# A change to a kernel

A Trainium2 kernel in Tile. Each change is traced through the code before it is run; then its result is given, and at the end why.

## The inputs

From the reference program:

~~~python
D_MODEL = 1024
BATCH = 1
SEQ = 1024
DEPTH = 2
D_MIX = D_MODEL
CONV_WIDTH = D_MIX // 4
CONV_GROUPS = 4
CONV_K = 31
MLA_HEADS = 8
MLA_NOPE = 64
MLA_ROPE = 32
MLA_QK = MLA_NOPE + MLA_ROPE
MLA_V = 64
MLA_WIDTH = MLA_HEADS * MLA_V
Q_LORA = 768
KV_LORA = 256
ROPE_THETA = 10000.0
Q_BLOCK = 128
SG_WIDTH = D_MIX - CONV_WIDTH - MLA_WIDTH
SG_HEADS = 4
SG_HEAD_DIM = SG_WIDTH // SG_HEADS
SG_CHUNK = 128
IN_SIZES = (CONV_WIDTH, CONV_WIDTH, CONV_WIDTH,
            Q_LORA, KV_LORA, MLA_ROPE, MLA_WIDTH,
            SG_WIDTH, SG_WIDTH, SG_WIDTH)
IN_COLS = 3 * CONV_WIDTH + Q_LORA + KV_LORA + MLA_ROPE + MLA_WIDTH + 3 * SG_WIDTH
EPS = 1e-6
kernel_name = 'hybrid_conv_mla_sgu_parallel_heads'
_drawn_inputs = setup_inputs
def setup_inputs(seed: int = 0) -> dict:
    key = jax.random.key(seed)
    ks = jax.random.split(key, 24)
    f32 = jnp.float32
    def nrm(k, shape, scale):
        return jax.random.normal(k, shape, f32) * scale
    def gain(k, shape):
        return 1.0 + 0.02 * jax.random.normal(k, shape, f32)
    L = DEPTH
    return {
        'x': jax.random.normal(ks[0], (BATCH, SEQ, D_MODEL), f32),
        'norm_g': gain(ks[1], (L, D_MODEL)),
        'w_in': nrm(ks[2], (L, D_MODEL, IN_COLS), D_MODEL ** -0.5),
        'conv_w': nrm(ks[3], (L, CONV_K, CONV_WIDTH), CONV_K ** -0.5),
        'conv_b': nrm(ks[4], (L, CONV_WIDTH), 0.01),
        'conv_ln_g': gain(ks[5], (L, CONV_WIDTH)),
        'conv_ln_b': nrm(ks[6], (L, CONV_WIDTH), 0.01),
        'conv_pw_w': nrm(ks[7], (L, CONV_WIDTH, CONV_WIDTH), CONV_WIDTH ** -0.5),
        'conv_pw_b': nrm(ks[8], (L, CONV_WIDTH), 0.01),
        'q_norm_g': gain(ks[9], (L, Q_LORA)),
        'w_uq': nrm(ks[10], (L, Q_LORA, MLA_HEADS * MLA_QK), Q_LORA ** -0.5),
        'kv_norm_g': gain(ks[11], (L, KV_LORA)),
        'w_ukv': nrm(ks[12], (L, KV_LORA, MLA_HEADS * (MLA_NOPE + MLA_V)), KV_LORA ** -0.5),
        'qk_q_g': gain(ks[13], (L, MLA_QK)),
        'qk_k_g': gain(ks[14], (L, MLA_QK)),
        'sg_ln_g': gain(ks[15], (L, SG_WIDTH)),
        'sg_ln_b': nrm(ks[16], (L, SG_WIDTH), 0.01),
        'sg_w': nrm(ks[17], (L, SG_HEADS, SG_CHUNK, SG_CHUNK), SG_CHUNK ** -0.5),
        'sg_b': 1.0 + nrm(ks[18], (L, SG_HEADS, SG_CHUNK), 0.1),
        'branch_norm_g': gain(ks[19], (L, D_MIX)),
        'w_out': nrm(ks[20], (L, D_MIX, D_MODEL), D_MIX ** -0.5),
    }
def setup_inputs(seed=0):
    import zlib
    import numpy as np
    out = dict(_drawn_inputs(seed))
    spreads = {}
    factors = {'conv_b': 5.094,
     'conv_ln_g': 4.318,
     'conv_ln_b': 8.0,
     'conv_pw_b': 5.572,
     'q_norm_g': 4.163,
     'qk_q_g': 4.172,
     'qk_k_g': 4.588,
     'sg_ln_g': 8.0,
     'sg_ln_b': 27.406,
     'branch_norm_g': 2.699}
    for name, (base, spread) in spreads.items():
        noise = np.random.default_rng([zlib.crc32(name.encode()), seed]).standard_normal(out[name].shape)
        drawn = base * np.exp(spread * noise) if base else spread * noise
        out[name] = __import__('jax').numpy.asarray(drawn.astype(out[name].dtype))
    for name, factor in factors.items():
        out[name] = (out[name] * factor).astype(out[name].dtype)
    return out
~~~

## The kernel

This version passes the check below. Parts that the changes do not touch are left out, as marked.

~~~python
import heapq
from contextlib import ExitStack
import numpy as np
import concourse.bass as bass
import concourse.tile as tile
from concourse import mybir
from concourse._compat import with_exitstack
F32 = mybir.dt.float32
F32R = mybir.dt.float32r
BF16 = mybir.dt.bfloat16
AF = mybir.ActivationFunctionType
ALU = mybir.AluOpType
AX = mybir.AxisListType
PSUM = bass.MemoryType.PSUM
DRAM = bass.MemoryType.DRAM
P = 128
S = 1024
D = 1024
NT = S // P
KC = D // P
L = 2
CW = 256
TAPS = 31
H = 8
NOPE = 64
ROPE = 32
DQK = NOPE + ROPE
DV = 64
MW = H * DV
QL = 768
KVL = 256
SW = 256
SH = 4
SD = SW // SH
EPS = 1e-6
MASKED = -1e30
C_A, C_GLU, C_ZC, C_CQ, C_CKV, C_KR, C_ZM, C_U, C_V, C_ZS = (
    0, 256, 512, 768, 1536, 1792, 1824, 2336, 2592, 2848)
UNITS = [
# ... lines 40 to 52 left out
PIECES = []
# ... lines 54 to 59 left out
PIECE_OFF = np.concatenate([[0], np.cumsum([k * n for _, k, n in PIECES])]).tolist()
W_TOT = PIECE_OFF[-1]
W_MAX = max(k * n for _, k, n in PIECES)
PC_CW, PC_CB, PC_LG, PC_LB, PC_SB, PC_QN, PC_KVN, PC_QG, PC_KG = (
    0, 62, 64, 66, 68, 72, 78, 80, 81)
PC_N = 82
PR_NG, PR_BG, PR_SLG, PR_SLB, PR_PB, PR_QR, PR_KR = (
    0, 1024, 2048, 2304, 2560, 2816, 2880)
PR_N = 2944
K_ID, K_MASK, K_CC, K_SS = 0, 128, 256, 512
K_N = 768
class Flow:
    def __init__(self):
        self.t = 0.0
        self.heap = []
        self.n = 0
        self.fill = []
        self.fill_t = 0.0
    def at(self, dt, fn):
        heapq.heappush(self.heap, (self.t + dt, self.n, fn))
        self.n += 1
    def step(self):
        while self.heap and self.heap[0][0] <= self.t:
            heapq.heappop(self.heap)[2]()
        while self.fill and self.fill_t <= self.t:
            dt, fn = self.fill.pop(0)
            self.fill_t += dt
            fn()
    def add_fill(self, dt, fns):
        if not self.fill:
            self.fill_t = max(self.fill_t, self.t)
        self.fill += [(dt, f) for f in fns]
    def drain(self):
        while self.heap or self.fill:
            if self.heap and (not self.fill or self.heap[0][0] <= self.fill_t):
                due, _, fn = heapq.heappop(self.heap)
                self.t = max(self.t, due)
                fn()
            else:
                self.t = max(self.t, self.fill_t)
                self.step()
@with_exitstack
def hybrid_trunk(ctx, tc, x, w, pc, pr, sgw, pww, cst, out):
    nc = tc.nc
    flow = Flow()
    def open_pool(name, side, bufs=1, **kw):
        cm = tc.tile_pool(name=name, bufs=bufs, side=side, reuse_waits="tile", **kw)
        return cm, cm.__enter__()
    def close_pool(cm):
        cm.__exit__(None, None, None)
    cp = ctx.enter_context(tc.tile_pool(name="cp", bufs=1, side="left"))
    wp = ctx.enter_context(tc.tile_pool(name="wp", bufs=1, side="left"))
    ps = ctx.enter_context(tc.tile_pool(name="ps", bufs=1, space=PSUM))
    dr = ctx.enter_context(tc.tile_pool(name="dr", bufs=1, space=DRAM))
    def bank(name):
        return ps.tile([P, 512], F32, tag="b1", bufs=4, name=name)
    def bank2(name):
        return ps.tile([P, 1024], F32, tag="b2", bufs=2, name=name)
    def mm(o, lhsT, rhs, start, stop):
        n, m = rhs.free_size(), lhsT.free_size()
        per = 4 if rhs.dtype == F32 else 1
        flow.t += max(per * n / 2400 + 0.0025, 0.107 * m / 128)
        nc.tensor.matmul(o, lhsT=lhsT, rhs=rhs, start=start, stop=stop)
    def mm3(o, lhs, rhs, start, stop):
        (lh, ll), (rh, rl) = lhs, rhs
        mm(o, lh, rh, start, False)
        mm(o, lh, rl, False, False)
        mm(o, ll, rh, False, stop)
    def tr(o, in_):
        flow.t += 0.109
        k = in_.shape[0]
        nc.tensor.transpose(out=o, in_=in_, identity=ident[:k, :k])
    def split(hi, lo, src):
        nc.scalar.copy(hi, src)
        nc.vector.tensor_tensor(out=lo, in0=src, in1=hi.bitcast(F32), op=ALU.subtract)
    def split_gain(hi, lo, src, gain):
        nc.scalar.activation(hi, src, AF.Identity, scale=gain)
        nc.vector.scalar_tensor_tensor(out=lo, in0=src, scalar=gain, in1=hi.bitcast(F32),
                                       op0=ALU.mult, op1=ALU.subtract)
    def rsqrt(out_, in_):
        nc.gpsimd.tensor_tensor(out=out_, in0=in_, in1=mhalf[:, :in_.shape[-1]], op=ALU.pow)
    def bc_mid(ap, n):
        return ap.unsqueeze(1).broadcast_to([ap.shape[0], n, ap.shape[-1]])
    def bc_last(ap, n):
        return ap.unsqueeze(2).broadcast_to([ap.shape[0], ap.shape[1], n])
    NP = len(PIECES)
    SLOTS, RAWS = 4, 2
    raws, parts = {}, {}
    def piece_dma(n):
        if n >= L * NP:
            return
        l, j = divmod(n, NP)
        _, k, nn = PIECES[j]
        sz = k * nn
        raws[n] = wp.tile([P, W_MAX], F32, tag="raw", bufs=RAWS, name=f"raw{n}")
        nc.sync.dma_start(raws[n][:, :sz], w[l, :, PIECE_OFF[j]:PIECE_OFF[j] + sz])
    def piece_split(n, eng=None, eng_hi=None):
        if n >= L * NP:
            return
        _, k, nn = PIECES[n % NP]
        sz = k * nn
        raw = raws.pop(n)
        wt = wp.tile([P, 2, W_MAX], F32R, tag="w", bufs=SLOTS, name=f"w{n}")
        if eng_hi:
            eng_hi.tensor_copy(wt[:, 0, :sz], raw[:, :sz])
        elif n % NP < 24:
            nc.scalar.copy(wt[:, 0, :sz], raw[:, :sz])
        else:
            nc.vector.tensor_copy(wt[:, 0, :sz], raw[:, :sz])
        (eng or nc.gpsimd).tensor_tensor(out=wt[:, 1, :sz], in0=raw[:, :sz],
                                         in1=wt[:, 0, :sz].bitcast(F32), op=ALU.subtract)
        parts[n] = [wt[:, s, :sz].rearrange("p (k n) -> p k n", n=nn) for s in (0, 1)]
        piece_dma(n + RAWS)
    WARM = 14
    VN_LAG = (18.0, 0.0)
    pending = []
    def next_split():
        if pending:
            n = pending.pop(0)
            name = PIECES[n % NP][0] if n < L * NP else ""
            fast = name in ("UQ0", "UQ1", "WO1", "V")
            piece_split(n, nc.vector if fast else None)
    def piece_done(n):
        pending.append(n + SLOTS)
        if PIECES[(n + SLOTS) % NP][0] != "WO0":
            flow.at(0.3, next_split)
    def late_splits():
        for n in list(pending):
            pending.pop(0)
            _, k, nn = PIECES[n % NP]
            sz = k * nn
            raw = raws.pop(n)
            wt = wp.tile([P, 2, W_MAX], F32R, tag="w", bufs=SLOTS, name=f"w{n}")
            nc.vector.tensor_copy(wt[:, 0, :sz], raw[:, :sz])
            yield
            for q in range(4):
# ... lines 196 to 198 left out
                if q == 3:
                    parts[n] = [wt[:, s, :sz].rearrange("p (k n) -> p k n", n=nn) for s in (0, 1)]
                    piece_dma(n + RAWS)
                yield
    class Unit:
        def __init__(self, l, name):
            js = [j for j, p_ in enumerate(PIECES) if p_[0] == name]
            self.base, self.kk, self.n = l * NP + js[0], PIECES[js[0]][1], len(js)
        def get(self, k):
            n = self.base + k // self.kk
            while n not in parts:
                next_split()
            hi, lo = parts[n]
            return hi[:, k % self.kk, :], lo[:, k % self.kk, :]
        def used(self, k, last):
            if last and (k + 1) % self.kk == 0:
                piece_done(self.base + k // self.kk)
    xmid = dr.tile([S, D], F32, name="xmid")
    yside = [dr.tile([S, CW + SW], F32, name=f"yside{l}") for l in range(L)]
    def layer_consts(l):
        pcs = cp.tile([P, PC_N], F32, tag="pcs", name=f"pcs{l}", bufs=2)
        nc.sync.dma_start(pcs, pc[l])
        rg = cp.tile([P, 128], F32, tag="rg", name=f"rg{l}")
        nc.sync.dma_start(rg, pr[l, PR_QR:PR_N].partition_broadcast(P))
        bgr = cp.tile([P, D], F32, tag="bgr", name=f"bgr{l}")
        nc.sync.dma_start(bgr, pr[l, PR_BG:PR_BG + D].partition_broadcast(P))
        dpc = cp.tile([P, 68], F32, tag="dpc", name=f"dpc{l}", bufs=2)
        nc.vector.tensor_scalar(dpc[:, 0:62], pcs[:, PC_CW:PC_CW + 62], 0.5, None, op0=ALU.mult)
        nc.vector.tensor_scalar(dpc[:, 62:66], pcs[:, PC_LG:PC_LG + 4], 0.5, None, op0=ALU.mult)
        nc.vector.tensor_tensor(out=dpc[:, 66:67], in0=pcs[:, PC_QG:PC_QG + 1],
                                in1=pcs[:, PC_KG:PC_KG + 1], op=ALU.mult)
        return pcs, rg, bgr, dpc
    def s0_load(l, i, pool):
        xt = pool.tile([P, D], F32, tag="xt", bufs=5, name=f"xt{l}_{i}")
        nc.sync.dma_start(xt, (x if l == 0 else xmid)[i * P:(i + 1) * P, :])
        return xt
    def s0_norm(l, i, xt, ng, pool, parts=1):
        jk = pool.tile([P, D], BF16, tag="s0jk", name="s0jk")
        st = pool.tile([P, 2], F32, tag="s0st", bufs=4, name=f"s0st{l}_{i}")
        nc.scalar.activation(jk, xt, AF.Square, accum_out=st[:, 0:1])
        nc.vector.tensor_scalar(st[:, 0:1], st[:, 0:1], 1.0 / D, EPS, op0=ALU.mult, op1=ALU.add)
        rsqrt(st[:, 1:2], st[:, 0:1])
        for q in range(parts):
            c = slice(q * D // parts, (q + 1) * D // parts)
            nc.vector.scalar_tensor_tensor(out=xt[:, c], in0=xt[:, c], scalar=st[:, 1:2],
                                           in1=ng[:, c], op0=ALU.mult, op1=ALU.mult)
        return xt
    def to_chan(src, dst, t0, name, halves=1):
        chan_of([src[:, k * P:(k + 1) * P] for k in range(KC)], dst, t0, name, halves)
    def chan_of(blocks, dst, t0, name, halves=1):
        n = KC // halves
        for k0 in range(0, KC, n):
            pt = bank2(name) if halves == 1 else bank(f"{name}_{k0}")
            for k in range(n):
                tr(pt[:, k * P:(k + 1) * P], blocks[k0 + k])
            split(dst[:, 0, k0:k0 + n, t0:t0 + P], dst[:, 1, k0:k0 + n, t0:t0 + P],
                  pt.rearrange("p (k t) -> p k t", t=P))
    ng = None
    h0_cm, h0p = open_pool("hT0_0", "left")
    hT = [h0p.tile([P, 2, KC, 512], F32R, name="hT0_0")]
    ng = h0p.tile([P, D], F32, name="ng")
    h1_cm, h1p = open_pool("hT1_0", "left")
    hT.append(h1p.tile([P, 2, KC, 512], F32R, name="hT1_0"))
    s_cm, sp = open_pool("S0", "right")
    a_cm, ap_ = open_pool("A0", "right")
    x_first = [s0_load(0, 0, sp)]
    nc.sync.dma_start(ng, pr[0, PR_NG:PR_NG + D].partition_broadcast(P))
    cst_sb = cp.tile([P, K_N], F32, name="cst_sb")
    nc.sync.dma_start(cst_sb[:, 0:256], cst[:, 0:256])
    piece_dma(0)
    piece_dma(1)
    x_first += [s0_load(0, i, sp) for i in range(1, 5)]
    mhalf = cp.tile([P, 64], F32, name="mhalf")
    nc.vector.memset(mhalf, -0.5)
    phalf = cp.tile([P, 8], F32, name="phalf")
    nc.vector.memset(phalf, 0.5)
    ones = cp.tile([P, 2], F32, name="ones")
# ... lines 276 to 279 left out
    zero_b = cp.tile([P, P], BF16, name="zero_b")
    nc.gpsimd.memset(zero_b, 0.0)
    warm = bank("warm")
    for _ in range(WARM):
        nc.tensor.matmul(warm.rearrange("p (a b) -> p a b", b=P), lhsT=zero_b,
                         rhs=bc_mid(zero_b, 4), start=True, stop=True)
    ident_b = cp.tile([P, P], BF16, name="ident_b")
    mask_b = cp.tile([P, P], BF16, name="mask_b")
    def late_consts():
        nc.sync.dma_start(cst_sb[:, 256:], cst[:, 256:])
        nc.vector.tensor_copy(ident_b, ident)
        nc.vector.tensor_copy(mask_b, cst_sb[:, K_MASK:K_MASK + P])
        return layer_consts(0)
    for l in range(L):
        last = l == L - 1
        if l > 0:
            h1_cm, h1p = open_pool(f"hT1_{l}", "left")
            hT.append(h1p.tile([P, 2, KC, 512], F32R, name=f"hT1_{l}"))
            a_cm, ap_ = open_pool(f"A{l}", "right")
        def hsel(i):
            t = hT[i // 4]
            t0 = (i % 4) * P
            return lambda k: (t[:, 0, k, t0:t0 + P], t[:, 1, k, t0:t0 + P])
        def tok(o, un, i, n, final):
            flow.step()
            hk = hsel(i)
            for k in range(KC):
                (hh, _), (wh, wl) = hk(k), un.get(k)
                mm(o, hh, wh[:, :n], k == 0, False)
                mm(o, hh, wl[:, :n], False, False)
            for k in range(KC):
                mm(o, hk(k)[1], un.get(k)[0][:, :n], False, k == KC - 1)
                un.used(k, final)
        def tok_pairs(name, done, before=None):
            un = Unit(l, name)
            for p in range(4):
                o = None
                for t in (0, 1):
                    if before:
                        before(2 * p + t)
                    o = o if t else bank(f"{name}_{l}_{p}")
                    tok(o[:, t * 256:(t + 1) * 256], un, 2 * p + t, 256, p == 3 and t == 1)
                done(p, o)
        def chan(un, c0, half, final, name):
            flow.step()
            o = bank(name)
            t = hT[half]
            for k in range(KC):
                wh, wl = un.get(k)
                mm3(o, (wh[:, c0:c0 + P], wl[:, c0:c0 + P]), (t[:, 0, k, :], t[:, 1, k, :]),
                    k == 0, k == KC - 1)
                un.used(k, final)
            return o
        pair = lambda o: o.rearrange("p (t c) -> p t c", c=256)
        vn = [ap_.tile([P, NT, SW], F32R, tag="vnzc", name=f"vn{l}")]
        ug = ap_.tile([P, NT, SW], F32, name=f"ug{l}")
        rows = ap_.tile([P, 3, 256], F32, name=f"rows{l}")
        slg, slb, pwb = (rows[:, n, :] for n in range(3))
        sgm = ap_.tile([P, SH, P], F32, name=f"sgm{l}")
        pwt = ap_.tile([P, 2, CW], F32, name=f"pwt{l}")
        def layer_norm_stats(srcs, mv, rstd):
            for t, s_ in enumerate(srcs):
                b6 = ap_.tile([P, 6], F32, tag="b6", bufs=4, name="b6")
                nc.vector.bn_stats(b6, s_)
                nc.vector.bn_aggr(mv[:, t, :], b6)
            nc.vector.tensor_scalar(rstd, mv[:, :, 1], EPS, None, op0=ALU.add)
            rsqrt(rstd, rstd)
        def v_done(p, o):
            vg = ap_.tile([P, 2, SW], F32, tag="e2k", bufs=5, name=f"vg{l}_{p}")
            nc.scalar.activation(vg, pair(o), AF.Gelu_apprx_tanh)
            def rest():
                mv = ap_.tile([P, 2, 2], F32, tag="mv", bufs=4, name="mv")
                rstd = ap_.tile([P, 2], F32, tag="rstd", bufs=4, name="rstd")
                layer_norm_stats([vg[:, 0, :], vg[:, 1, :]], mv, rstd)
                for t in (0, 1):
                    nc.vector.tensor_scalar(vg[:, t, :], vg[:, t, :], mv[:, t, 0:1],
                                            rstd[:, t:t + 1], op0=ALU.subtract, op1=ALU.mult)
                flow.at(VN_LAG[l], gains)
            def gains():
                nc.gpsimd.tensor_tensor(out=vg, in0=vg, in1=bc_mid(slg, 2), op=ALU.mult)
                nc.gpsimd.tensor_tensor(out=vg, in0=vg, in1=bc_mid(slb, 2), op=ALU.add)
                if p % 2 == 0:
                    vn.append(sp.tile([P, NT // 2, SW], F32R, tag="xt", bufs=5, name=f"vl{l}_{p}"))
                hi, lo = vn[0][:, 2 * p:2 * p + 2, :], vn[-1][:, p % 2 * 2:p % 2 * 2 + 2, :]
                nc.scalar.copy(hi, vg)
                nc.gpsimd.tensor_tensor(out=lo, in0=vg, in1=hi.bitcast(F32), op=ALU.subtract)
            flow.at(0.8, rest)
        def rows_load():
            nc.sync.dma_start(rows, pr[l, PR_SLG:PR_QR].rearrange("(n c) -> n c", c=256)
                              .partition_broadcast(P))
            nc.sync.dma_start(sgm, sgw[l])
            nc.sync.dma_start(pwt, pww[l])
        if l == 0:
            xts = dict(enumerate(x_first))
            hs0 = {0: s0_norm(0, 0, xts.pop(0), ng, sp, 2)}
            piece_split(0, eng_hi=nc.vector)
            to_chan(hs0.pop(0), hT[0], 0, "pth0_0", 2)
            piece_split(1, nc.vector)
            hs0[1] = s0_norm(0, 1, xts.pop(1), ng, sp)
            consts = []
            def before(i):
                if i + 1 < NT:
                    to_chan(hs0.pop(i + 1), hT[(i + 1) // 4], (i + 1) % 4 * P, f"pth0_{i + 1}")
                for j in ([2] if i == 0 else [3, 4] if i == 1 else [i + 3]):
                    if j < NT:
                        hs0[j] = s0_norm(0, j, xts.pop(j), ng, sp)
                if i + 5 < NT:
                    xts[i + 5] = s0_load(0, i + 5, sp)
                if i == 1:
                    piece_split(2)
                if i == 3:
                    rows_load()
                    consts.append(late_consts())
                    piece_split(3)
            tok_pairs("V", v_done, before)
            cs = consts[0]
        else:
            rows_load()
            def s0_rest(i):
                to_chan(hs1[i], hT[1], i % 4 * P, f"pth{l}_{i}")
            def s0_last():
                xt = s0_load(l, 7, sp)
                def norm():
                    hs1[7] = s0_norm(l, 7, xt, ng, sp)
                    flow.at(2.5, lambda: s0_rest(7))
                flow.at(2.5, norm)
            s0_last()
            for i in range(4, 7):
                flow.at(1.0 + 1.5 * (i - 4), lambda i=i: s0_rest(i))
            tok_pairs("V", v_done)
        pcs, rg, bgr, dpc = cs
        qrg, krg = rg[:, 0:64], rg[:, 64:128]
        accs = []
        for ct in (0, 1):
            yp = ap_.tile([P, TAPS - 1 + S], F32, tag="yp", bufs=2, name=f"yp{l}_{ct}")
            nc.gpsimd.memset(yp[:, :TAPS - 1], 0.0)
            un = Unit(l, f"A{ct}")
            for half in (0, 1):
                g_ps = chan(un, 128, half, False, f"glu{l}_{ct}{half}")
                tg = ap_.tile([P, 512], F32, tag="e2k", bufs=5, name="tg")
                nc.scalar.activation(tg, g_ps, AF.Tanh, scale=0.5)
                a_ps = chan(un, 0, half, half == 1, f"a{l}_{ct}{half}")
                c0 = TAPS - 1 + half * 512
                nc.vector.scalar_tensor_tensor(out=yp[:, c0:c0 + 512], in0=tg, scalar=1.0, in1=a_ps,
                                               op0=ALU.add, op1=ALU.mult)
            acc = ap_.tile([P, S], F32, tag="acc", bufs=2, name=f"acc{l}_{ct}")
            accs.append(acc)
            def tap(j, ct=ct, yp=yp, acc=acc):
                wc = dpc[:, ct * TAPS + j:ct * TAPS + j + 1]
                if j == 0:
                    nc.vector.tensor_scalar(acc, yp[:, 0:S], wc, pcs[:, PC_CB + ct:PC_CB + ct + 1],
                                            op0=ALU.mult, op1=ALU.add)
                else:
                    nc.vector.scalar_tensor_tensor(out=acc, in0=yp[:, j:j + S], scalar=wc, in1=acc,
                                                   op0=ALU.mult, op1=ALU.add)
            flow.add_fill(1.45, [lambda j=j, f=tap: f(j) for j in range(TAPS)])
        nc.gpsimd.affine_select(out=sgm, in_=sgm, pattern=[[0, SH], [1, P]],
                                compare_op=ALU.is_ge, fill=0.0, base=0, channel_multiplier=-1)
        sgs = sp.tile([P, 2, SH, P], F32R, tag="xt", bufs=5, name=f"sgs{l}")
        nc.scalar.copy(sgs[:, 0], sgm)
        nc.gpsimd.tensor_tensor(out=sgs[:, 1], in0=sgm, in1=sgs[:, 0].bitcast(F32), op=ALU.subtract)
        def u_done(p, o):
            nc.scalar.activation(ug[:, 2 * p:2 * p + 2, :], pair(o), AF.Gelu_apprx_tanh)
        tok_pairs("U", u_done)
        def mix(g):
            o = bank(f"mix{l}_{g}")
            o3 = o.rearrange("p (c d) -> p c d", d=SD)
            gc = slice(g * SD, (g + 1) * SD)
            mm(o3, sgs[:, 0, g, :], vn[0][:, :, gc], True, False)
            for q in (0, 1):
                mm(o3[:, q * 4:q * 4 + 4, :], sgs[:, 0, g, :], vn[1 + q][:, :, gc], False, False)
            mm(o3, sgs[:, 1, g, :], vn[0][:, :, gc], False, True)
            nc.vector.scalar_tensor_tensor(out=ug[:, :, gc], in0=o3,
                                           scalar=pcs[:, PC_SB + g:PC_SB + g + 1],
                                           in1=ug[:, :, gc], op0=ALU.add, op1=ALU.mult)
        def silu2(o, dst, shape):
            t = ap_.tile(shape, F32, tag="e2k", bufs=5, name="tz")
            nc.scalar.activation(t, o, AF.Tanh, scale=0.5)
            nc.vector.scalar_tensor_tensor(out=dst, in0=t, scalar=1.0, in1=o,
                                           op0=ALU.add, op1=ALU.mult)
        def branch_out(y, i0, c0):
            st = ap_.tile([P, 4], F32, tag="bst", bufs=4, name="bst")
            jk = ap_.tile([P, 256], F32, tag="jk", bufs=1, name="jk")
            for t in (0, 1):
                nc.scalar.activation(jk, y[:, t, :], AF.Square, accum_out=st[:, t:t + 1])
            def rest():
                nc.vector.tensor_scalar(st[:, 0:2], st[:, 0:2], 1.0 / 256, 4.0 * EPS,
                                        op0=ALU.mult, op1=ALU.add)
                rsqrt(st[:, 2:4], st[:, 0:2])
                g0 = 0 if c0 == 0 else CW + MW
                for t in (0, 1):
                    nc.vector.scalar_tensor_tensor(
                        out=y[:, t, :], in0=y[:, t, :], scalar=st[:, 2 + t:3 + t],
                        in1=bgr[:, g0:g0 + 256], op0=ALU.mult, op1=ALU.mult)
                dst = yside[l][i0 * P:(i0 + 2) * P, c0:c0 + 256].rearrange("(t p) c -> p t c", p=P)
                flow.at(1.5, lambda: nc.sync.dma_start(dst, y))
            flow.at(1.0, rest)
        def zs_done(p, o):
            zz = ap_.tile([P, 512], F32, tag="e2k", bufs=5, name="zz")
            silu2(o, zz, [P, 512])
            u = ug[:, 2 * p:2 * p + 2, :]
            nc.gpsimd.tensor_tensor(out=u, in0=u, in1=pair(zz), op=ALU.mult)
            flow.at(3.0, lambda: branch_out(u, 2 * p, CW))
        def zs_before(i):
            if i in (0, 1):
                mix(2 * i)
                mix(2 * i + 1)
        tok_pairs("ZS", zs_done, zs_before)
        zc = ap_.tile([P, NT, CW], F32, tag="vnzc", name=f"zc{l}")
        def zc_done(p, o):
            silu2(o, zc[:, 2 * p:2 * p + 2, :].rearrange("p t c -> p (t c)"), [P, 512])
        tok_pairs("ZC", zc_done)
        def conv_norm(p):
# ... lines 493 to 497 left out
            mv = ap_.tile([P, 2, 2], F32, tag="mv", bufs=4, name="mvc")
            rstd = ap_.tile([P, 2], F32, tag="rstd", bufs=4, name="rstdc")
            layer_norm_stats([o[:, :256], o[:, 256:]], mv, rstd)
            nt = ap_.tile([P, 2, CW], F32, tag="nt", bufs=1, name="nt")
            for t in (0, 1):
                nc.vector.tensor_scalar(nt[:, t, :], o[:, t * 256:(t + 1) * 256], mv[:, t, 0:1],
                                        rstd[:, t:t + 1], op0=ALU.subtract, op1=ALU.mult)
            flow.at(4.5, lambda: conv_swish(p, nt))
        def conv_swish(p, nt):
            b = bank(f"cb{l}_{p}")
# ... lines 508 to 510 left out
            sT = ap_.tile([P, 2, 256], F32, tag="sT", bufs=1, name="sT")
            th = ap_.tile([P, 2, 256], F32, tag="th", bufs=1, name="th")
# ... lines 513 to 519 left out
            nc.vector.scalar_tensor_tensor(out=sT, in0=th, scalar=1.0, in1=sT,
                                           op0=ALU.add, op1=ALU.mult)
            if not pws:
                pws.append(parts_of(pwt, "pws", nc.gpsimd))
            ss = parts_of(sT, f"ss{p}", nc.vector)
            flow.at(4.0, lambda: conv_point(p, ss))
        pws = []
        def parts_of(a, name, eng):
            t = sp.tile([P, 2, 2, 256], F32R, tag="xt", bufs=5, name=f"{name}_{l}")
            nc.scalar.copy(t[:, 0], a)
            eng.tensor_tensor(out=t[:, 1], in0=a, in1=t[:, 0].bitcast(F32), op=ALU.subtract)
            return t
        def conv_point(p, ss):
            y = bank(f"cy{l}_{p}")
            pw = pws[0]
            for t in (0, 1):
                for ct in (0, 1):
                    mm3(y[:, t * 256:(t + 1) * 256], [ss[:, a, ct, t * P:(t + 1) * P] for a in (0, 1)],
                        (pw[:, 0, ct, :], pw[:, 1, ct, :]), ct == 0, ct == 1)
            yc = ap_.tile([P, 2, CW], F32, tag="yc", bufs=2, name="yc")
            nc.vector.scalar_tensor_tensor(out=yc, in0=pair(y), scalar=0.5, in1=bc_mid(pwb, 2),
                                           op0=ALU.mult, op1=ALU.add)
            nc.gpsimd.tensor_tensor(out=yc, in0=yc, in1=zc[:, 2 * p:2 * p + 2, :], op=ALU.mult)
            flow.at(2.5, lambda: branch_out(yc, 2 * p, 0))
        flow.add_fill(5.5, [lambda p=p: conv_norm(p) for p in range(4)])
        zsm = cp.tile([P, NT, MW], F32, tag="zsm", name=f"zsm{l}")
        kr = cp.tile([P, NT, ROPE], F32, tag="kr", name=f"kr{l}")
        def zm_done(p, o):
            silu2(pair(o), zsm[:, 2 * p:2 * p + 2, 0:256], [P, 2, 256])
# ... lines 549 to 559 left out
        cqT = cpool.tile([P, 2, 6, S], F32R, name=f"cqT{l}")
        ms = cp.tile([P, 2, NT], F32, tag="ms", name=f"ms{l}")
        def latent(o, dst, c, half, gcol, first, acc):
            tk = slice(half * 512, (half + 1) * 512)
            split_gain(dst[:, 0, c, tk], dst[:, 1, c, tk], o, gcol)
            if first:
                nc.scalar.activation(acc, o, AF.Square)
            else:
                sq = cpool.tile([P, 512], F32, tag="sq", bufs=2, name="sq")
                nc.scalar.activation(sq, o, AF.Square)
                nc.gpsimd.tensor_tensor(out=acc, in0=acc, in1=sq, op=ALU.add)
        def mean_sq(which, half, acc, n):
            o = bank(f"ms{l}_{which}{half}")
            for t in range(4):
                mm(o[:, 2 * t:2 * t + 1], acc[:, t * P:(t + 1) * P], ones[:, 0:1], True, True)
            src = o[:, 0:8].rearrange("p (t two) -> p t two", two=2)[:, :, 0]
            nc.vector.tensor_scalar(ms[:, which, half * 4:half * 4 + 4], src, 1.0 / n, EPS,
                                    op0=ALU.mult, op1=ALU.add)
        c2_cm, c2pool = open_pool(f"C2_{l}", "right")
        ckvT = c2pool.tile([P, 2, 2, S], F32R, name=f"ckvT{l}")
        tabs = [cpool.tile([P, NT, ROPE], F32, name=f"tab{n}_{l}") for n in (0, 1)]
        krs = cpool.tile([P, NT, ROPE], F32, name=f"krs{l}")
        krot = cpool.tile([P, NT, ROPE], F32, name=f"krot{l}")
        rkv = cpool.tile([P, NT], F32, name=f"rkv{l}")
        skv = cpool.tile([P, NT], F32, name=f"skv{l}")
        qeps = cpool.tile([P, NT], F32, name=f"qeps{l}")
        keps = cpool.tile([P, NT], F32, name=f"keps{l}")
        def tables(gg):
            nc.gpsimd.tensor_tensor(out=tabs[0], in0=cc, in1=bc_mid(gg[:, 0:32], NT), op=ALU.mult)
            nc.gpsimd.tensor_tensor(out=tabs[1], in0=ss_, in1=bc_mid(gg[:, 32:64], NT), op=ALU.mult)
        def key_prep():
            tables(krg)
            nc.scalar.activation(krs, kr, AF.Square)
            nc.vector.tensor_reduce(out=keps, in_=krs, axis=AX.X, op=ALU.add)
            nc.vector.tensor_scalar(keps, keps, DQK * EPS, None, op0=ALU.add)
            nc.gpsimd.tensor_tensor(out=krot, in0=kr, in1=tabs[0], op=ALU.mult)
            for a, b in ((0, 16), (16, 0)):
                nc.gpsimd.tensor_tensor(out=krs[:, :, a:a + 16], in0=kr[:, :, b:b + 16],
                                        in1=tabs[1][:, :, a:a + 16], op=ALU.mult)
            nc.gpsimd.tensor_tensor(out=krot, in0=krot, in1=krs, op=ALU.add)
            tables(qrg)
        def kv_scales():
            rsqrt(rkv, ms[:, 0, :])
            nc.gpsimd.tensor_tensor(out=skv, in0=ms[:, 0, :], in1=phalf, op=ALU.pow)
            nc.vector.tensor_tensor(out=keps, in0=keps, in1=ms[:, 0, :], op=ALU.mult)
        flow.at(3.0, key_prep)
        un = Unit(l, "CKV")
        for half in (0, 1):
            acc = c2pool.tile([P, 512], F32, tag="sqa", bufs=2, name="sqkv")
# ... lines 609 to 614 left out
        for u in range(3):
            un = Unit(l, f"CQ{u}")
            for half in (0, 1):
                for c in (0, 1):
                    o = chan(un, c * P, half, half == 1 and c == 1, f"cq{l}_{u}{c}{half}")
                    if sqq is None:
                        sqq = [c2pool.tile([P, 512], F32, tag="sqa", bufs=2, name=f"sqq{n}")
# ... lines 622 to 630 left out
        ksb = qp.tile([P, NT, H, DQK], F32, name=f"ksb{l}")
        vsb = qp.tile([P, NT, MW], F32, name=f"vsb{l}")
        qsb = qp.tile([P, NT, H, DQK], F32, name=f"qsb{l}")
        def key_out(i, kps):
            sq = cpool.tile([P, 512], F32, tag="sq", bufs=2, name="sqk")
# ... lines 636 to 639 left out
            kst = cpool.tile([P, 2, H], F32, tag="kst", bufs=3, name="kst")
# ... lines 641 to 644 left out
            def scale():
                nc.vector.tensor_tensor(out=kn, in0=kn, in1=bc_last(kst[:, 0, :], NOPE),
                                        op=ALU.mult)
                nc.vector.tensor_scalar(kst[:, 1, :], kst[:, 0, :], skv[:, i:i + 1], None,
                                        op0=ALU.mult)
                nc.vector.tensor_tensor(out=ksb[:, i, :, NOPE:DQK], in0=bc_mid(krot[:, i, :], H),
                                        in1=bc_last(kst[:, 1, :], ROPE), op=ALU.mult)
# ... lines 652 to 669 left out
        def query_out(u, i, o):
            hs = slice(4 * u, 4 * u + 4)
            o3 = o[:, :384].rearrange("p (h d) -> p h d", d=DQK)
            sq = cpool.tile([P, 512], F32, tag="sq", bufs=2, name="sqq_")
# ... lines 674 to 676 left out
            qs = cpool.tile([P, 4], F32, tag="qs", bufs=3, name="qs")
# ... lines 678 to 681 left out
            t2 = cpool.tile([P, 4, ROPE], F32, tag="t2", bufs=2, name="t2")
            def scale():
                nc.vector.tensor_tensor(out=qsb[:, i, hs, :], in0=qsb[:, i, hs, :],
                                        in1=bc_last(qs, DQK), op=ALU.mult)
                for a, b in ((0, 16), (16, 0)):
                    nc.gpsimd.tensor_tensor(out=t2[:, :, a:a + 16], in0=qr[:, :, b:b + 16],
                                            in1=bc_mid(tabs[1][:, i, a:a + 16], 4), op=ALU.mult)
                flow.at(1.0, rot)
            def rot():
                nc.vector.tensor_tensor(out=qr, in0=qr, in1=bc_mid(tabs[0][:, i, :], 4), op=ALU.mult)
                nc.vector.tensor_tensor(out=qr, in0=qr, in1=t2, op=ALU.add)
            flow.at(2.3, scale)
        uq = [Unit(l, "UQ0"), Unit(l, "UQ1")]
        def query(u, i):
            tk = slice(i * P, (i + 1) * P)
            flow.step()
            o = bank(f"qps{l}_{u}{i}")
            for k in range(6):
                mm3(o[:, :384], (cqT[:, 0, k, tk], cqT[:, 1, k, tk]), uq[u].get(k), k == 0, k == 5)
                uq[u].used(k, i == NT - 1)
            query_out(u, i, o)
# ... lines 703 to 709 left out
        def side_load(i, conv, sgu):
            tk = slice(i * P, (i + 1) * P)
            nc.sync.dma_start(conv, yside[l][tk, 0:CW])
            nc.sync.dma_start(sgu, yside[l][tk, CW:])
        def mla_norm(i, ym, pool):
            st = pool.tile([P, 2], F32, tag="yst", bufs=4, name="yst")
            nc.scalar.activation(ym, zsm[:, i, :], AF.Square, accum_out=st[:, 0:1])
            nc.vector.tensor_scalar(st[:, 0:1], st[:, 0:1], 1.0 / MW, 4.0 * EPS,
                                    op0=ALU.mult, op1=ALU.add)
            rsqrt(st[:, 1:2], st[:, 0:1])
            nc.vector.scalar_tensor_tensor(out=ym, in0=zsm[:, i, :], scalar=st[:, 1:2],
                                           in1=bgr[:, CW:CW + MW], op0=ALU.mult, op1=ALU.mult)
        def early_load(i):
            sd = t1p.tile([P, 512], F32, tag="qkraw", bufs=2, name="yse")
            side_load(i, sd[:, 0:CW], sd[:, CW:])
            early_src[i] = [sd]
        def early_norm(i):
            ym = t1p.tile([P, 512], F32, tag=("p03", "os")[i], bufs=(1, 2)[i], name="yme")
            mla_norm(i, ym, t1p)
            early_src[i].append(ym)
        def open_t():
            flow.drain()
            close_pool(c_cm)
            cm, tp = open_pool(f"T{l}", "right")
            t_cm.append(cm)
            return tp
        attention(nc, flow, t1p, open_t, late_splits, [lambda i=i: query(1, i) for i in range(2, NT)],
                  bank, bank2, mm, mm3, tr, split, ident_b, mask_b,
                  ksb, qsb, vsb, zsm, dpc[:DQK, 66:67], (early_load, early_norm), l)
        close_pool(t_cm[0])
        if not last:
            ncs = layer_consts(l + 1)
            s_cm, sp = open_pool(f"S{l + 1}", "right")
        ya_cm, yp_ = open_pool(f"Ya{l}", "right")
        yT, yns = {}, {}
        def y_load(i):
            yn = yns[i] = yp_.tile([P, D], F32, tag="yn", bufs=3, name="yn")
            side_load(i, yn[:, 0:CW], yn[:, CW + MW:])
        def y_norm(i):
            mla_norm(i, yns[i][:, CW:CW + MW], yp_)
        def y_tile(i, pool):
            yT[i] = pool.tile([P, 2, KC, P], F32R, name=f"yT{l}_{i}")
            return yT[i]
        def y_out(un, c, i, final):
            o = bank(f"po{l}_{c}_{i}")
            part = lambda a, k: yT[i][:, a, k, :]
            if final:
                for k in range(KC):
                    mm3(o, (part(0, k), part(1, k)), un.get(k), k == 0, k == KC - 1)
                    un.used(k, True)
            else:
                for k in range(KC):
                    for b in (0, 1):
                        mm(o, part(0, k), un.get(k)[b], k == 0 and b == 0, False)
                for k in range(KC):
                    mm(o, part(1, k), un.get(k)[0], False, k == KC - 1)
            y_add(o, c, i)
        def y_add(o, c, i):
            xr = xrs.pop((c, i))
            nc.vector.tensor_tensor(out=xr, in0=o, in1=xr, op=ALU.add)
            nc.sync.dma_start((out if last else xmid)[i * P:(i + 1) * P, c * 512:(c + 1) * 512], xr)
        xrs = {}
        def x_load(c, i):
            xr = xrs[c, i] = yp_.tile([P, 512], F32, tag="xr", bufs=3, name="xr")
            nc.sync.dma_start(xr, (x if l == 0 else xmid)[i * P:(i + 1) * P, c * 512:(c + 1) * 512])
        seq = [(c, i) for c in (0, 1) for i in range(NT)]
        for i in (0, 1):
            sd, ym = early_src.pop(i)
            blk = lambda t, k: t[:, k * P:(k + 1) * P]
            chan_of([blk(sd, 0), blk(sd, 1)] + [blk(ym, k) for k in range(4)] + [blk(sd, 2), blk(sd, 3)],
                    y_tile(i, yp_), 0, f"pty{l}_{i}")
            y_load(i + 2)
            y_norm(i + 2)
# ... lines 783 to 786 left out
        yb_cm, ybp = open_pool(f"Yb{l}", "right")
        if not last:
            h0_cm, h0p = open_pool(f"hT0_{l + 1}", "left")
            nhT = [h0p.tile([P, 2, KC, 512], F32R, name=f"hT0_{l + 1}")]
            ng = h0p.tile([P, D], F32, name=f"ng{l + 1}")
            nc.sync.dma_start(ng, pr[l + 1, PR_NG:PR_NG + D].partition_broadcast(P))
        def s0_next(j):
            xt = s0_load(l + 1, j, sp)
            def norm():
                h = hs1[j] = s0_norm(l + 1, j, xt, ng, sp)
                if j < 4:
                    flow.at(3.5, lambda: to_chan(h, nhT[0], j * P, f"pth{l + 1}_{j}"))
            flow.at(2.5, norm)
        hs1 = {}
        units = [Unit(l, "WO0"), Unit(l, "WO1")]
        for n, (c, i) in enumerate(seq):
            if n + 4 < NT:
                y_norm(n + 4)
            if n + 5 < NT:
                y_load(n + 5)
            if n + 2 < NT:
                to_chan(yns.pop(n + 2), y_tile(n + 2, ybp), 0, f"pty{l}_{n + 2}")
            if n + 2 < len(seq):
                x_load(*seq[n + 2])
            flow.step()
            y_out(units[c], c, i, i == NT - 1)
            if not last and c == 1 and i < 7:
                flow.at(2.0, lambda i=i: s0_next(i))
        flow.drain()
        close_pool(yb_cm)
        close_pool(ya_cm)
        if not last:
            hT, cs = nhT, ncs
def attention(nc, flow, t1p, open_t, late_splits, extra, bank, bank2, mm, mm3, tr, split, ident_b, mask_b,
              ksb, qsb, vsb, zsm, kgain, early, l):
    heads, probs, outs, vhs = {}, {}, {}, {}
    busy = {"act": flow.t, "dve": flow.t}
    LAG = 0.1
    SL_K, SL_S, SL_T, SL_P = 0.0, 0.0, 0.0, 0.0
    QKPOS = (2, 0, 7, 6, 5)
    SORD = (0, 1, 2, 3, 7, 6, 5, 4)
    PRIO = (0, 2, 1)
    WPOS = (1, 3, 6, 4)
    splits = None
    pool = {"t1": t1p}
    def est(eng, dur, ready):
        busy[eng] = max(busy[eng], ready + LAG) + dur
        return busy[eng]
# ... lines 835 to 837 left out
    def v_split(h):
        vh = vhs[h] = pool["t"].tile([P, NT, 2, DV], F32R, tag="vh", bufs=2, name=f"vh{l}_{h}")
        hc = vsb[:, :, h * DV:(h + 1) * DV]
        nc.vector.tensor_copy(vh[:, :, 0, :], hc)
        est("dve", 0.35, flow.t)
        nc.gpsimd.tensor_tensor(out=vh[:, :, 1, :], in0=hc, in1=vh[:, :, 0, :].bitcast(F32),
                                op=ALU.subtract)
    def qk_part(h, which, half):
        p_ = pool["t"] if h % 2 else t1p
        if h not in heads:
            heads[h] = [p_.tile([P, 2, S], F32R, tag=t, name=f"{t}{l}_{h}") for t in ("qT", "kT")]
        o = bank(f"qkt{l}_{h}{which}{half}")
        src, dst = (qsb, heads[h][0]) if which == "q" else (ksb, heads[h][1])
        for t in range(4):
            tr(o[:DQK, t * P:(t + 1) * P], src[:, half * 4 + t, h, :])
        tk = slice(half * 512, (half + 1) * 512)
        hi, lo = dst[:DQK, 0, tk], dst[:DQK, 1, tk]
        raw = t1p.tile([P, 512], F32, tag="qkraw", bufs=2, name="qkraw")[:DQK, :]
        if which == "q":
            nc.scalar.copy(raw, o[:DQK, :])
        else:
            nc.scalar.activation(raw, o[:DQK, :], AF.Identity, scale=kgain)
        nc.vector.tensor_copy(hi, raw)
        nc.gpsimd.tensor_tensor(out=lo, in0=raw, in1=hi.bitcast(F32), op=ALU.subtract)
        f = est("act", 0.55, flow.t)
        b1_free.remove(min(b1_free))
        b1_free.append(f)
        t_ready[h, which, half] = est("dve", 0.35, f) + (1.5 if h else 5.0)
    def score(h, i):
        qT, kT = heads[h]
        tk = slice(i * P, (i + 1) * P)
        n = (i + 1) * P
        nb = 1 if i < 4 else 2
        wd = n // nb
        o = bank2(f"s{l}_{h}_{i}")
# ... lines 873 to 877 left out
        src = o.rearrange("p (b n) -> p b n", n=512)[:, :nb, :wd]
        st = probs.setdefault((h, i // 4), {})
        if "sum" not in st:
            st["sum"] = t1p.tile([P, 3, 4], F32, tag="rsum", bufs=4, name=f"rs{l}_{h}_{i}")
        sm = st["sum"]
        t = i % 4
        nc.vector.tensor_reduce(out=sm[:, 1, t:t + 1], in_=src if nb > 1 else o[:, :wd],
                                axis=AX.XY if nb > 1 else AX.X, op=ALU.max, negate=True)
        if i < 4:
            pr_ = t1p.tile([P, n], F32, tag=f"p0{i}", name=f"p{l}_{h}_{i}")
        else:
            pr_ = pool["t"].tile([P, S], F32, tag="p1", bufs=4, name=f"p{l}_{h}_{i}")
        nc.scalar.activation(pr_[:, :n].rearrange("p (b n) -> p b n", b=nb), src, AF.Exp,
                             bias=sm[:, 1, t:t + 1], accum_out=sm[:, 0, t:t + 1])
        st[t] = pr_
# ... lines 893 to 897 left out
    def ptrans(h, half, j):
        st = probs[h, half]
# ... lines 900 to 910 left out
        pT = pool["t"].tile([P, 2, 512], F32R, tag="pT", bufs=3, name=f"pT{l}_{h}{half}{j}")
# ... lines 912 to 918 left out
    def pv(h, half, j, pT, tk):
# ... lines 920 to 930 left out
        os_ = t1p.tile([DV, 512], F32, tag="os", bufs=2, name="os")
# ... lines 932 to 934 left out
    def finish(h, half, os_):
        b = bank(f"ot{l}_{h}{half}")
        for t in range(4):
            tr(b[:, t * DV:(t + 1) * DV], os_[:, t * P:(t + 1) * P])
        z = zsm[:, half * 4:half * 4 + 4, h * DV:(h + 1) * DV]
        nc.vector.tensor_tensor(out=z, in0=b[:, 0:4 * DV].rearrange("p (t d) -> p t d", d=DV), in1=z,
                                op=ALU.mult)
        f = est("dve", 0.35, flow.t)
        b1_free.remove(min(b1_free))
        b1_free.append(f)
# ... lines 945 to 986 left out
    def t_when():
        if "t" not in pool or not tq or n_pt >= 3:
            return None
        h, half, j = tq[0]
        off = max(0, j - 4 * half)
        if any((h, 4 * half + t) not in s_ready for t in range(off, 4)):
            return None
        if any(k not in s_ready for k in [(h, 4 * half + t) for t in range(4)]):
            return None
        return max([s_ready[h, 4 * half + t] for t in range(off, 4)] + [min(b1_free), min(pt_free)]) + SL_T
    def p_when():
        return pq[0][0] + SL_P if pq else None
# ... lines 999 to 1011 left out
        flow.t = max(flow.t, when)
# ... lines 1013 to 1057 left out
    def chunks(a):
        return a.reshape(L, -1, P, a.shape[-1]).transpose(0, 2, 1, 3)
    parts = []
    for _, cols in UNITS:
# ... lines 1062 to 1070 left out
    def col(a):
        return a.reshape(L, -1, P).transpose(0, 2, 1)
# ... lines 1073 to 1081 left out
    def swap(g):
        r = g[:, NOPE:]
        return [r, r[:, ROPE // 2:], r[:, :ROPE // 2]]
# ... lines 1085 to 1096 left out
        np.eye(P, dtype=np.float32), np.where(ki <= qi, 0.0, MASKED).astype(np.float32),
# ... lines 1098 to 1100 left out
_INS = ["x", "w", "pc", "pr", "sgw", "pww", "cst"]
def kernel(**inputs):
# ... lines 1103 to 1108 left out
    for name in _INS:
        a = np.ascontiguousarray(packed[name])
        arrays[f"in_{name}_dram"] = a
        args.append(nc.dram_tensor(f"in_{name}_dram", a.shape, mybir.dt.from_np(a.dtype),
                                   kind="ExternalInput").ap())
    args.append(nc.dram_tensor("out_0_dram", (S, D), F32, kind="ExternalOutput").ap())
# ... lines 1115 to 1119 left out
~~~

## The check

Each version is built for the chip and then run in the instruction-level simulator with its race detector on. The run must end, and the outputs must be finite and agree with the reference within bounds. A version can fail by a data race, a semaphore race, a deadlock, NaN or inf, wrong values, a read of memory that it has not written, or a refusal by the build. The simulator fills memory that was never written with NaN and refuses most reads of bytes that still belong to an earlier tile. Tile gives a tile its slot at its first write; tiles of one tag take their slots in the order in which the code first writes them, while other ready work may be reordered; a deadlock over slots is found when the kernel is built.

## Change 1, to the kernel above

~~~diff
--- before.py
+++ after.py
@@ -229,20 +229,22 @@
                                 in1=pcs[:, PC_KG:PC_KG + 1], op=ALU.mult)
         return pcs, rg, bgr, dpc
     def s0_load(l, i, pool):
-        xt = pool.tile([P, D], F32, tag="xt", bufs=5, name=f"xt{l}_{i}")
-        nc.sync.dma_start(xt, (x if l == 0 else xmid)[i * P:(i + 1) * P, :])
+        xt = pool.tile([P, D], F32, tag="h", bufs=5, name=f"xt{l}_{i}")
+        nc.sync.dma_start(xt, x[i * P:(i + 1) * P, :])
         return xt
-    def s0_norm(l, i, xt, ng, pool, parts=1):
-        jk = pool.tile([P, D], BF16, tag="s0jk", name="s0jk")
+    def s0_norm(l, i, xt, ng, pool, parts=1, dst=None):
+        jk = dst
+        if dst is None:
+            dst, jk = xt, pool.tile([P, D], BF16, tag="s0jk", name="s0jk")
         st = pool.tile([P, 2], F32, tag="s0st", bufs=4, name=f"s0st{l}_{i}")
         nc.scalar.activation(jk, xt, AF.Square, accum_out=st[:, 0:1])
         nc.vector.tensor_scalar(st[:, 0:1], st[:, 0:1], 1.0 / D, EPS, op0=ALU.mult, op1=ALU.add)
         rsqrt(st[:, 1:2], st[:, 0:1])
         for q in range(parts):
             c = slice(q * D // parts, (q + 1) * D // parts)
-            nc.vector.scalar_tensor_tensor(out=xt[:, c], in0=xt[:, c], scalar=st[:, 1:2],
+            nc.vector.scalar_tensor_tensor(out=dst[:, c], in0=xt[:, c], scalar=st[:, 1:2],
                                            in1=ng[:, c], op0=ALU.mult, op1=ALU.mult)
-        return xt
+        return dst
     def to_chan(src, dst, t0, name, halves=1):
         chan_of([src[:, k * P:(k + 1) * P] for k in range(KC)], dst, t0, name, halves)
     def chan_of(blocks, dst, t0, name, halves=1):
@@ -345,7 +347,7 @@
             nc.vector.tensor_scalar(rstd, mv[:, :, 1], EPS, None, op0=ALU.add)
             rsqrt(rstd, rstd)
         def v_done(p, o):
-            vg = ap_.tile([P, 2, SW], F32, tag="e2k", bufs=5, name=f"vg{l}_{p}")
+            vg = ap_.tile([P, 2, SW], F32, tag="e2k", bufs=5 - l, name=f"vg{l}_{p}")
             nc.scalar.activation(vg, pair(o), AF.Gelu_apprx_tanh)
             def rest():
                 mv = ap_.tile([P, 2, 2], F32, tag="mv", bufs=4, name="mv")
@@ -359,7 +361,7 @@
                 nc.gpsimd.tensor_tensor(out=vg, in0=vg, in1=bc_mid(slg, 2), op=ALU.mult)
                 nc.gpsimd.tensor_tensor(out=vg, in0=vg, in1=bc_mid(slb, 2), op=ALU.add)
                 if p % 2 == 0:
-                    vn.append(sp.tile([P, NT // 2, SW], F32R, tag="xt", bufs=5, name=f"vl{l}_{p}"))
+                    vn.append(sp.tile([P, NT // 2, SW], F32R, tag="h", bufs=5 - l, name=f"vl{l}_{p}"))
                 hi, lo = vn[0][:, 2 * p:2 * p + 2, :], vn[-1][:, p % 2 * 2:p % 2 * 2 + 2, :]
                 nc.scalar.copy(hi, vg)
                 nc.gpsimd.tensor_tensor(out=lo, in0=vg, in1=hi.bitcast(F32), op=ALU.subtract)
@@ -397,14 +399,7 @@
             rows_load()
             def s0_rest(i):
                 to_chan(hs1[i], hT[1], i % 4 * P, f"pth{l}_{i}")
-            def s0_last():
-                xt = s0_load(l, 7, sp)
-                def norm():
-                    hs1[7] = s0_norm(l, 7, xt, ng, sp)
-                    flow.at(2.5, lambda: s0_rest(7))
-                flow.at(2.5, norm)
-            s0_last()
-            for i in range(4, 7):
+            for i in range(4, 8):
                 flow.at(1.0 + 1.5 * (i - 4), lambda i=i: s0_rest(i))
             tok_pairs("V", v_done)
         pcs, rg, bgr, dpc = cs
@@ -416,7 +411,7 @@
             un = Unit(l, f"A{ct}")
             for half in (0, 1):
                 g_ps = chan(un, 128, half, False, f"glu{l}_{ct}{half}")
-                tg = ap_.tile([P, 512], F32, tag="e2k", bufs=5, name="tg")
+                tg = ap_.tile([P, 512], F32, tag="e2k", bufs=5 - l, name="tg")
                 nc.scalar.activation(tg, g_ps, AF.Tanh, scale=0.5)
                 a_ps = chan(un, 0, half, half == 1, f"a{l}_{ct}{half}")
                 c0 = TAPS - 1 + half * 512
@@ -435,7 +430,7 @@
             flow.add_fill(1.45, [lambda j=j, f=tap: f(j) for j in range(TAPS)])
         nc.gpsimd.affine_select(out=sgm, in_=sgm, pattern=[[0, SH], [1, P]],
                                 compare_op=ALU.is_ge, fill=0.0, base=0, channel_multiplier=-1)
-        sgs = sp.tile([P, 2, SH, P], F32R, tag="xt", bufs=5, name=f"sgs{l}")
+        sgs = sp.tile([P, 2, SH, P], F32R, tag="h", bufs=5 - l, name=f"sgs{l}")
         nc.scalar.copy(sgs[:, 0], sgm)
         nc.gpsimd.tensor_tensor(out=sgs[:, 1], in0=sgm, in1=sgs[:, 0].bitcast(F32), op=ALU.subtract)
         def u_done(p, o):
@@ -453,7 +448,7 @@
                                            scalar=pcs[:, PC_SB + g:PC_SB + g + 1],
                                            in1=ug[:, :, gc], op0=ALU.add, op1=ALU.mult)
         def silu2(o, dst, shape):
-            t = ap_.tile(shape, F32, tag="e2k", bufs=5, name="tz")
+            t = ap_.tile(shape, F32, tag="e2k", bufs=5 - l, name="tz")
             nc.scalar.activation(t, o, AF.Tanh, scale=0.5)
             nc.vector.scalar_tensor_tensor(out=dst, in0=t, scalar=1.0, in1=o,
                                            op0=ALU.add, op1=ALU.mult)
@@ -475,7 +470,7 @@
                 flow.at(1.5, lambda: nc.sync.dma_start(dst, y))
             flow.at(1.0, rest)
         def zs_done(p, o):
-            zz = ap_.tile([P, 512], F32, tag="e2k", bufs=5, name="zz")
+            zz = ap_.tile([P, 512], F32, tag="e2k", bufs=5 - l, name="zz")
             silu2(o, zz, [P, 512])
             u = ug[:, 2 * p:2 * p + 2, :]
             nc.gpsimd.tensor_tensor(out=u, in0=u, in1=pair(zz), op=ALU.mult)
@@ -525,7 +520,7 @@
             flow.at(4.0, lambda: conv_point(p, ss))
         pws = []
         def parts_of(a, name, eng):
-            t = sp.tile([P, 2, 2, 256], F32R, tag="xt", bufs=5, name=f"{name}_{l}")
+            t = sp.tile([P, 2, 2, 256], F32R, tag="h", bufs=5 - l, name=f"{name}_{l}")
             nc.scalar.copy(t[:, 0], a)
             eng.tensor_tensor(out=t[:, 1], in0=a, in1=t[:, 0].bitcast(F32), op=ALU.subtract)
             return t
@@ -770,7 +765,12 @@
             nc.sync.dma_start((out if last else xmid)[i * P:(i + 1) * P, c * 512:(c + 1) * 512], xr)
         xrs = {}
         def x_load(c, i):
-            xr = xrs[c, i] = yp_.tile([P, 512], F32, tag="xr", bufs=3, name="xr")
+            if c == 1 and not last:
+                xt = xts[i] = sp.tile([P, D], F32, tag="xt", bufs=2, name=f"xt{l + 1}_{i}")
+                nc.sync.dma_start(xt[:, 0:512], xmid[i * P:(i + 1) * P, 0:512])
+                xr = xrs[c, i] = xt[:, 512:]
+            else:
+                xr = xrs[c, i] = yp_.tile([P, 512], F32, tag="xr", bufs=2, name="xr")
             nc.sync.dma_start(xr, (x if l == 0 else xmid)[i * P:(i + 1) * P, c * 512:(c + 1) * 512])
         seq = [(c, i) for c in (0, 1) for i in range(NT)]
         for i in (0, 1):
@@ -790,13 +790,12 @@
             nhT = [h0p.tile([P, 2, KC, 512], F32R, name=f"hT0_{l + 1}")]
             ng = h0p.tile([P, D], F32, name=f"ng{l + 1}")
             nc.sync.dma_start(ng, pr[l + 1, PR_NG:PR_NG + D].partition_broadcast(P))
+        xts = {}
         def s0_next(j):
-            xt = s0_load(l + 1, j, sp)
-            def norm():
-                h = hs1[j] = s0_norm(l + 1, j, xt, ng, sp)
-                if j < 4:
-                    flow.at(3.5, lambda: to_chan(h, nhT[0], j * P, f"pth{l + 1}_{j}"))
-            flow.at(2.5, norm)
+            h = hs1[j] = sp.tile([P, D], F32, tag="h", bufs=4, name=f"h{l + 1}_{j}")
+            s0_norm(l + 1, j, xts.pop(j), ng, sp, dst=h)
+            if j < 4:
+                flow.at(3.5, lambda: to_chan(h, nhT[0], j * P, f"pth{l + 1}_{j}"))
         hs1 = {}
         units = [Unit(l, "WO0"), Unit(l, "WO1")]
         for n, (c, i) in enumerate(seq):
@@ -810,8 +809,8 @@
                 x_load(*seq[n + 2])
             flow.step()
             y_out(units[c], c, i, i == NT - 1)
-            if not last and c == 1 and i < 7:
-                flow.at(2.0, lambda i=i: s0_next(i))
+            if not last and c == 1:
+                flow.at(1.5, lambda i=i: s0_next(i))
         flow.drain()
         close_pool(yb_cm)
         close_pool(ya_cm)
~~~

### Trace

1. Hunks in order.
 - `s0_load`: tag "xt" becomes "h" (5 bufs), source always `x`.
 - `s0_norm`: optional `dst`. With it the Square result lands in `dst` and the product goes there too.
 - `v_done`, `tg`, `silu2`, `zs_done`: tag "e2k" gets `5 - l` slots.
 - `vl`, `sgs`, `parts_of`: tag "h" with `5 - l` slots.
 - Layer 1 start: `s0_last` is removed and `s0_rest` runs for 4..7.
 - `x_load`: for c == 1 outside the last layer, a [P, D] tile "xt" (2 bufs) in `sp`, low half from `xmid`, high half from `x`. Otherwise "xr" with 2 bufs instead of 3.
 - `s0_next`: takes `xts.pop(j)` and writes a new "h" tile (4 bufs). It now runs for all 8 tiles, at 1.5.

2. Do the slot counts agree within each pool? In S0 every "h" user has 5 (`s0_load`, and `5 - l` with l = 0). In S1, `s0_next` runs with l = 0 and says 4; the layer 1 users say 5 - 1 = 4. `s0_load` is no longer called for layer 1, since both its callers there are gone. Deferred functions read `l` late, but `open_t` drains and the layer end calls `flow.drain()`, so none crosses into the next `l`. Lines 508 to 510 and 513 to 519 (conv_swish) are left out and not guessed at.

3. Space. S1 before, without the small `s0st` tag: 5 x 4096 + 2048 (BF16 `s0jk`) = 22528 bytes. After, again without `s0st`: 2 x 4096 + 4 x 4096 = 24576, because `s0jk` is not allocated when `dst` is given. That is +2048. While Ya1 and Yb are open on top in layer 0's projection, "xr" drops from 3 x 2048 to 2 x 2048, which is -2048, so the net is 0. In layer 1's A phase "e2k" goes from 5 x 2048 to 4 x 2048, so the net is again 0. In S1, `vl`, `sgs` and `parts_of` tiles are 4096 bytes each, no larger than `h`. The lines closing S1 and A1 are left out.

4. Who fills `xt` before `s0_norm` reads it? For c == 1, `x_load(1, i)` is called at n = 6 + i. Low half: `xmid[i rows, 0:512]`, whose writer is the DMA in `y_add(o, 0, i)` at n = i, six trips earlier: n = 0 for i = 0 and n = 7 for i = 7 (read at n = 13). `xmid` is a DRAM tile of pool `dr`, so the read is ordered on that write by a completion semaphore, as the Trainium skill's DMA page requires for dependent DMAs. High half: `xr = xt[:, 512:]`, loaded from `x[..., 512:1024]`, then `out=xr, in0=o, in1=xr` adds the PSUM result. That half is also the value sent to `xmid`. Thus `xt` holds the full new row block, equal to the old reload.

5. Does every `xts.pop(j)` find its key? `y_out` for n = 8 + j ends, then `s0_next(j)` is queued at +1.5. `x_load(1, j)` was at n = 6 + j. `xts = {}` stands before the loop, and the first c == 1 load is at n = 6. The calls before the loop (lines 783 to 786) are left out, but `seq[0]` and `seq[1]` have c = 0. All keys exist.

6. Slots of "xt": two slots, three tiles wanted. At n = 8, `x_load(1, 2)` is written in code before `y_out(1, 0)`, while `xt` 0 and 1 hold both slots. Can tile 2 ever get one? It waits for the accessors of tile 0: `y_add(1, 0)`, its store to `xmid`, and `s0_norm(0)`. A `y_out` adds 24 x 0.216 = 5.2 to `flow.t`; the step at n = 9 sees no advance past the due time, so `s0_next(0)` is emitted by the step at n = 10, before `y_out(1, 2)`. None of tile 0's accessors needs tile 2. `y_out(1, 1)` uses tile 1. So the wait graph runs from tile 2 back to tile 0 only.

7. The store of tile 0 sits on the sync queue, later in the code than the waiting load of tile 2. Would the load block it? First writes of one tag keep code order; other ready work may pass a load without a slot. The passing code has a related shape: "yn" has 3 bufs, tiles 2, 3 and 4 are live at n = 0, and `y_load(5)` precedes `to_chan(yns.pop(2), ...)`. That shape does not have the store on the same queue, so the stated reordering is what closes this one. "xr" with 2 bufs is the same case: `x_load(0, 2)` waits for the add and store of (0, 0), which need only tile 0. Middle trip: tile 5 loads after `s0_norm(3)`, emitted at n = 13 while `y_out(1, 5)` is emitted later in that trip. Last: tile 7 waits for `s0_norm(5)`, emitted at n = 15 before `y_out(1, 7)`.

8. "h" in S1. Tiles h0..h3 fill four slots. h4 (`s0_next(4)`, n = 14) needs `to_chan` of h0, queued 3.5 after `s0_next(0)` and so emitted at n = 11. `to_chan` of h3 follows `s0_next(3)` at n = 13 and is emitted at n = 14. h6 and h7 come in the drain and take the slots of h2 and h3. No circle: `to_chan` of h0..h3 needs "b2" banks and `nhT[0]`, not later "h" tiles.

9. Layer 1: h4..h7 hold all four slots until `s0_rest`. `vl1_0` follows h4, `vl1_2` h5, `sgs` h6, `pws` h7. `ss0` then waits for `vl1_0`, whose last readers are the mixes in `zs_before(0)` and `zs_before(1)`, emitted before the conv_norm fills are added. `ss1` and `ss2` follow `vl1_2` and `sgs`, also freed by the mixes; `ss3` follows `ss0` through `conv_point(0)`. That point needs `pws` and `ss0`, both present.

10. Is `hT[1]` written before token tile 4 of "V" reads it? `s0_rest` 4..7 fall at 1.0, 2.5, 4.0 and 5.5. A `tok` adds 24 x 0.109 = 2.6, so the step of tile 3, at 7.9 or later, has emitted all four. Tile 4 reads afterwards. `hs1[7]` exists because the layer-end drain runs `s0_next(7)`, and its pool S1 stays open beneath Ya and Yb.

11. "e2k" with four slots in layer 1: four `vg` tiles fill it, and `tg` waits for `gains` of p = 0. `gains` needs `vl1_0`, freed by `s0_rest(4)`, and the vector and gpsimd work, none of which waits on `tg`. In `zs_done` the inner `tz` is written first, then `zz`, at two slots per call.

12. `s0_norm` with `dst`: ScalarE writes junk to all of `h`, then VectorE overwrites it with `xt * rstd * ng`. These are tracked writes to one tile in code order. Operands are F32 in SBUF starting at partition 0. `xt` is only read, so the store of its high half is undisturbed. `accum_out` is unchanged. Layer 0 takes the `dst is None` path as before. `s0_load` reading `x` is right, as only layer 0 calls it.

13. Weighing. Values stay the same, each new read has an earlier writer, and the byte totals balance. The riskiest new access is the load of `xt` tile i + 2 into a slot still needed by a later-coded add, store and norm of tile i. It is closed by `s0_norm(l + 1, j, xts.pop(j), ng, sp, dst=h)` being emitted before the add that needs tile j + 2, with no edge back. Remaining doubt is a slot deadlock at build. The forecast is a pass.

Verdict before the run: it passes the check (chance of passing: 86 in 100).

### Result

The version passed the check.

## Why change 1 passed

A near version deadlocked:

~~~text
DeadlockException: Deadlock detected!
Tile h1_0_6172 (needed by I-6178, InstTensorScalarPtr from kernel.py::246) is waiting for a slot of tag 'xt' of pool 'S1' (bufs=5); all of that tag's slots are held by xt1_0_6029, xt1_1_6059, xt1_2_6089, xt1_3_6139, xt1_4_6169.
Tile s0st1_4_6352 (needed by I-6353, InstActivation from kernel.py::241) is waiting for a slot of tag 's0st' of pool 'S1' (bufs=4); all of that tag's slots are held by s0st1_0_6174, s0st1_1_6211, s0st1_2_6259, s0st1_3_6307.
Tile w42_6780 (needed by I-6781, InstTensorCopy from kernel.py::166) is waiting for a slot of tag 'w' of pool 'wp' (bufs=4); all of that tag's slots are held by w38_6436, w39_6441, w40_6446, w41_6451.
[cut]
~~~

From that version to this one (the hunks that bear on the fault; 8 others are left out):

~~~diff
--- before.py
+++ after.py
@@ -229,13 +229,12 @@
                                 in1=pcs[:, PC_KG:PC_KG + 1], op=ALU.mult)
         return pcs, rg, bgr, dpc
-    def s0_tile(l, i, pool, name="xt"):
-        return pool.tile([P, D], F32, tag="xt", bufs=5, name=f"{name}{l}_{i}")
     def s0_load(l, i, pool):
-        xt = s0_tile(l, i, pool)
+        xt = pool.tile([P, D], F32, tag="h", bufs=5, name=f"xt{l}_{i}")
         nc.sync.dma_start(xt, x[i * P:(i + 1) * P, :])
         return xt
     def s0_norm(l, i, xt, ng, pool, parts=1, dst=None):
-        dst = xt if dst is None else dst
-        jk = pool.tile([P, D], BF16, tag="s0jk", name="s0jk")
+        jk = dst
+        if dst is None:
+            dst, jk = xt, pool.tile([P, D], BF16, tag="s0jk", name="s0jk")
         st = pool.tile([P, 2], F32, tag="s0st", bufs=4, name=f"s0st{l}_{i}")
         nc.scalar.activation(jk, xt, AF.Square, accum_out=st[:, 0:1])
@@ -768,9 +767,9 @@
         def x_load(c, i):
             if c == 1 and not last:
-                xt = xts[i] = s0_tile(l + 1, i, sp)
+                xt = xts[i] = sp.tile([P, D], F32, tag="xt", bufs=2, name=f"xt{l + 1}_{i}")
                 nc.sync.dma_start(xt[:, 0:512], xmid[i * P:(i + 1) * P, 0:512])
                 xr = xrs[c, i] = xt[:, 512:]
             else:
-                xr = xrs[c, i] = yp_.tile([P, 512], F32, tag="xr", bufs=3, name="xr")
+                xr = xrs[c, i] = yp_.tile([P, 512], F32, tag="xr", bufs=2, name="xr")
             nc.sync.dma_start(xr, (x if l == 0 else xmid)[i * P:(i + 1) * P, c * 512:(c + 1) * 512])
         seq = [(c, i) for c in (0, 1) for i in range(NT)]
@@ -794,5 +793,6 @@
         xts = {}
         def s0_next(j):
-            h = hs1[j] = s0_norm(l + 1, j, xts.pop(j), ng, sp, dst=s0_tile(l + 1, j, sp, "h"))
+            h = hs1[j] = sp.tile([P, D], F32, tag="h", bufs=4, name=f"h{l + 1}_{j}")
+            s0_norm(l + 1, j, xts.pop(j), ng, sp, dst=h)
             if j < 4:
                 flow.at(3.5, lambda: to_chan(h, nhT[0], j * P, f"pth{l + 1}_{j}"))
~~~

The easiest break is the slot cycle between a loaded row block and its normalised copy. `s0_norm` now reads `xt` and writes a different tile, so `xt` cannot be released until `h` has a slot.

In the near version both came from `s0_tile`: one tag "xt", `bufs=5`. `x_load` runs two trips ahead, and `s0_next(0)` is emitted only in the step at n = 10, after `x_load(1, 4)`. The five slots then hold `xt1_0` to `xt1_4`. The message shows `h1_0` needed by I-6178, the `InstTensorScalarPtr` that first writes `dst`. That instruction is also the last reader of `xt1_0`, so it waits for a slot that only its own completion can free. The `s0st` and `w` waits are likely consequences.

The passing version gives `h` its own tag (`tag="h", bufs=4`) and `xt` two slots. `h1_0` finds a free slot whatever `xt` holds. `xt1_2` waits only for the add, store and norm of `xt1_0`, none of which needs `xt1_2`. `h1_4` waits for `to_chan` of `h1_0`, emitted at n = 11.

The deciding rule comes from the stated Tile behaviour and the message: slots are given at first write, in code order within one tag. The older kernel normalised in place, so it never needed a second tile. A chip run of this version is not run.

The trace in hindsight. The forecast was right. Steps 6 and 8 decided it: separate tags, with `xt` waiting back to `xt` two tiles earlier and `h` back to `h` four earlier.

One slip, in step 3: "While Ya1 and Yb are open on top in layer 0's projection"; `open_pool(f"Ya{l}", "right")` makes it Ya0. The byte sums recount correctly: 22528, 24576, +2048 and -2048.

Step 9 rests partly on the left-out part of `conv_swish`, step 3 on unprinted closes of S1 and A1, and step 7 on lines before the loop for "yn". Step 7's doubt about a store behind a waiting load, and step 13's about a build deadlock, are settled by the pass.

To carry over. When an in-place step becomes source-to-destination and loads run ahead, check whether both tiles share a tag: if prefetched sources can take every slot before the first destination is written, the source's last reader waits on itself.
